# A change to a kernel

A Trainium2 kernel in raw Bass. Each change is traced through the code before it is run; then its result is given, and at the end why.

## The inputs

From the reference program:

~~~python
D_MODEL = 1024
BATCH = 1
SEQ = 512
DEPTH = 1
GRID_W = 64
CTX_LEN = 256
NORM_EPS = 1e-6
N_MOD = 6
NA_HEADS = 16
NA_HEAD_DIM = 64
NA_WIDTH = NA_HEADS * NA_HEAD_DIM
NA_KH = 8
NA_KW = 16
ROPE_BASE = 10000.0
SSD_WIDTH = 2 * D_MODEL
SSD_HEAD_DIM = 64
SSD_HEADS = SSD_WIDTH // SSD_HEAD_DIM
SSD_GROUPS = 4
SSD_STATE = 128
SSD_CONV = 5
SSD_CHUNK = 128
SSD_XBC = SSD_WIDTH + 2 * SSD_GROUPS * SSD_STATE
N_EXPERTS = 16
EXPERT_FF = 2048
EC_CAPACITY_FACTOR = 2
IN_COLS = 3 * NA_WIDTH + SSD_WIDTH + SSD_XBC + 2 * SSD_HEADS + 2 * D_MODEL
DEPTH_2 = 2
HEAD_DIM = 64
N_HEADS = D_MODEL // HEAD_DIM
N_HEADS_A = N_HEADS // 4
N_HEADS_B = N_HEADS // 4
N_HEADS_C = N_HEADS - N_HEADS_A - N_HEADS_B
WIDTH_A = N_HEADS_A * HEAD_DIM
WIDTH_B = N_HEADS_B * HEAD_DIM
WIDTH_C = N_HEADS_C * HEAD_DIM
DIFF_DIM = HEAD_DIM // 2
ROPE_THETA = 500000.0
ROPE_FRACTION = 4
Q_BLOCK = 128
MOBA_BLOCK = 256
MOBA_TOPK = 3
MOBA_Q_CHUNK = 32
SW_BLOCK = 128
CONV_WIDTH = 3
EPS = 1e-6
def setup_inputs(seed=0):
    out = dict(first_inputs(seed))
    for name, value in second_inputs(seed + 1).items():
        if name != "x":
            out[name + "_2"] = value
    return out
def setup_inputs(seed=0):
    import zlib
    import numpy as np
    out = dict(_drawn_inputs(seed))
    spreads = {}
    factors = {'norm_post_ffn': 7.358,
     'na_rpb': 8.0,
     'ssd_d_skip': 3.347,
     'g_mix_2': 3.477,
     'lambda_k1_2': 4.677,
     'lambda_q2_2': 3.232,
     'lambda_k2_2': 3.15,
     'g_diff_2': 5.768,
     'g_ffn_2': 3.087,
     'conv_b_2': 5.911,
     'g_final_2': 2.839}
    for name, (base, spread) in spreads.items():
        noise = np.random.default_rng([zlib.crc32(name.encode()), seed]).standard_normal(out[name].shape)
        drawn = base * np.exp(spread * noise) if base else spread * noise
        out[name] = jnp.asarray(drawn.astype(out[name].dtype))
    for name, factor in factors.items():
        out[name] = (out[name] * factor).astype(out[name].dtype)
    return out
~~~

## The kernel

This version passes the check below. Parts that the changes do not touch are left out, as marked.

~~~python
import math
import numpy as np
import concourse.bass as bass
from concourse import mybir
from contextlib import ExitStack
F32 = mybir.dt.float32
I32 = mybir.dt.int32
ALU = mybir.AluOpType
ACT = mybir.ActivationFunctionType
AX = mybir.AxisListType
EPS = 1e-6
NEG = -1e30
MAGIC = 12582912.0
WSLOT = 2048
CQ, CK, CV, CZ, CX, CB, CC, CDT, CGN, CGS = 0, 1024, 2048, 3072, 5120, 7168, 7680, 8192, 8256, 9280
def shape_constants():
    parts, at, n = [], {}, 0
# ... lines 18 to 20 left out
        at[name] = (n, n + a.shape[1])
        parts.append(a)
        n += a.shape[1]
    def mark(group):
        at[group] = (sum(b - a for g, (a, b) in at.items() if len(g) == 1), n)
# ... lines 26 to 56 left out
    pos = np.where(((p % 64) < 32)[:, None], (t // 64)[None, :], (t % 64)[None, :]).astype(np.float32)
    ang = (pos * inv[p % 16][:, None]).astype(np.float32).astype(np.float64)
# ... lines 59 to 71 left out
    put("iota", np.tile(col[None, :], (128, 1)))
# ... lines 73 to 76 left out
        self.at, self.count, self.final = {}, {}, False
    def restart(self):
        self.count, self.final = {}, True
    def up(self, sem, *keys, by=1):
        v = self.count.get(id(sem), 0) + by
        self.count[id(sem)] = v
        for k in keys:
            assert self.at.setdefault(k, (sem, v)) == (sem, v), k
        return sem, by
    def now(self, sem):
        return sem, self.count.get(id(sem), 1)
    def mark(self, key, sem):
        v = (sem, self.count[id(sem)])
        assert self.at.setdefault(key, v) == v, key
# ... lines 91 to 100 left out
        self.bufs, self.place = bufs, {}
# ... lines 102 to 104 left out
    def take(self, key, among=None):
        free = [k for k in among or range(len(self.bufs)) if k not in self.held]
        k = min(free, key=lambda k: self.taken.get(k, k - 100))
        self.n += 1
        before, self.taken[k], self.user[k], self.place[key] = self.user.get(k), self.n, key, k
        return self.bufs[k], before
    def hold(self, *keys):
        self.held.update(self.place[key] for key in keys)
    def let(self, *keys):
        for key in keys:
# ... lines 115 to 117 left out
    def of(self, key):
        return self.bufs[self.place.get(key, 0)]
# ... lines 120 to 129 left out
def run(steps):
    for _ in steps:
        pass
# ... lines 133 to 135 left out
def build(nc, A, out):
    ctx = ExitStack()
    with ctx:
        arena = ctx.enter_context(nc.sbuf_tensor("arena", [128, 53200], F32))
        psum = ctx.enter_context(nc.psum_tensor("psum", [128, 4096], F32))
        sems = {}
        def S(name):
            if name not in sems:
                sems[name] = ctx.enter_context(nc.semaphore(name))
            return sems[name]
        M = Marks()
        up, at, now, mark = M.up, M.get, M.now, M.mark
        def sb(a, n):
            return arena[:, a:a + n]
        def r3(ap, n):
            return ap.rearrange("p (a b) -> p a b", b=n)
        def bc(ap, n):
            return ap.unsqueeze(2).to_broadcast([ap.shape[0], ap.shape[1], n])
        def rep(ap, n):
            return ap.unsqueeze(1).to_broadcast([ap.shape[0], n, ap.shape[1]])
# ... lines 156 to 162 left out
        at_ = A["at"]
# ... lines 164 to 170 left out
        def con(name):
            return cplace[name]
        consts = place(at_["a"][1])
        csrc = con_load("a", consts)
        ident, ones, sel = con("ident"), con("ones"), con("sel")
        NW = 5
        WR = place(NW * WSLOT)
# ... lines 178 to 183 left out
        BASE = top[0]
# ... lines 185 to 188 left out
        mc = modc.rearrange("p (c j w) -> p c j w", c=4, w=2)
        PS = Pool([psum[:, 512 * i:512 * i + 512] for i in range(8)])
        PALL, PA, PG = list(range(8)), [3, 4, 5, 6, 7], [0, 1, 2]
# ... lines 192 to 195 left out
        W = ring([WR[:, i * WSLOT:(i + 1) * WSLOT] for i in range(NW)])
        slots = list(range(NW))
        def sp_block(sp, key, nk, n, src):
            buf, before = W.take(key, slots)
            if before:
                sp.wait_ge(*at("wfree", before))
            sp.dma_start(r3(buf[:, 0:nk * n], n), src).then_inc(*up(S(f"w_in{W.place[key]}"), ("wfull", key), by=16))
        def sp_cols(sp, nm, src, rows, c0, n, r0=0):
# ... lines 204 to 207 left out
        def wt(nm, kt, n):
            return W.of((nm, kt // 4))[:, (kt % 4) * n:(kt % 4 + 1) * n]
        def open_bank(pe, key, pool):
            bank, before = PS.take(key, pool)
            if before:
                pe.wait_ge(*at("free", before))
            return bank
# ... lines 215 to 234 left out
        def pe_turn(pe, key, pool, tiles, done):
            b = open_bank(pe, key, pool)
            for c, x in enumerate(tiles):
                k, m = x.shape[0], x.shape[1]
                t = pe.transpose(b[0:m, c * k:(c + 1) * k], x, ident[0:k, 0:k])
            t.then_inc(*up(S(done), ("full", key)))
# ... lines 241 to 258 left out
        HT = r3(sb(BASE, 6144), 768)
        PB = BASE + 6144
# ... lines 261 to 334 left out
        def dve_turned(dve, nm, nt, HTd, scale_of, shift_of):
            for j in range(0, 8, 2):
                dve.wait_ge(*at("full", (nm, "HT", j)))
                b = PS.of((nm, "HT", j))[:, 0:nt * 128]
                if shift_of is None:
                    t = dve.tensor_scalar(HTd[:, j, :], b, scale_of(j), None, ALU.mult)
                else:
                    t = dve.tensor_scalar(HTd[:, j, :], b, scale_of(j), shift_of(j), ALU.mult, ALU.add)
                t.then_inc(*up(S("dve_turn"), ("free", (nm, "HT", j)), ("HT", nm, j)))
        def act_turned(act, nm, nt, HTd, scale_of, shift_of):
            for j in range(1, 8, 2):
                act.wait_ge(*at("full", (nm, "HT", j)))
                b = PS.of((nm, "HT", j))[:, 0:nt * 128]
                if shift_of is None:
                    t = act.activation(HTd[:, j, :], b, ACT.Copy, bias=0.0, scale=scale_of(j))
                else:
                    t = act.activation(HTd[:, j, :], b, ACT.Identity, bias=shift_of(j), scale=scale_of(j))
                t.then_inc(*up(S("act_turn"), ("free", (nm, "HT", j)), ("HT", nm, j)))
# ... lines 353 to 440 left out
        ER = bufs(4, 512)
# ... lines 442 to 651 left out
            dve.tensor_copy(ac3[:, :, 32:64], r3(b[:, 192:384], 32)).then_inc(*up(v, ("free", "ac"), ("ac",)))
# ... lines 653 to 1027 left out
        def att_steps(units, turn, values, scores, pre=None):
# ... lines 1029 to 1125 left out
                            dve.scalar_tensor_tensor(out=Sb[:, n:n + kn], in0=PS.of((tag, i, c, p))[:, 0:kn], scalar=u["scale"],
                                                     in1=bias, op0=ALU.mult, op1=ALU.add).then_inc(*up(d, *keys))
# ... lines 1128 to 1171 left out
        def pe_rope_proj(pe, nm, i, src, key, pool):
            b = open_bank(pe, (key, "raw"), pool)
            for kt in range(8):
                if i == 0 and kt % 4 == 0:
                    pe.wait_ge(*at("wfull", (nm, kt // 4)))
                mm = pe.matmul(b, wt(nm, kt, 256)[:, i * 128:(i + 1) * 128], src[:, kt, 0:512], start=kt == 0, stop=kt == 7)
# ... lines 1178 to 1208 left out
        SB = PB + 5120 + 3072 + at_["d"][1] - at_["d"][0]
        assert SB <= FREE
        nsets = []
        for o in (PB, SB):
            nsets.append((r3(sb(o, 1536), 768), r3(sb(o + 1536, 2048), 512), r3(sb(o + 3584, 1536), 256)))
        ntmp = [tuple(sb(PB + 5120 + 1536 * i + 512 * j, 512) for j in range(3)) for i in range(2)]
# ... lines 1215 to 1231 stand in the diff
        nacos, nasin, rna, colmask = con("nacos"), con("nasin"), con("rna"), con("colmask")
# ... lines 1233 to 1239 left out
        def pe_na_proj(pe, n, pool):
            if n == 0:
                pe.wait_ge(*at("dcon"))
            for r in range(4):
                nm, i = ("qk"[r // 2], n), r % 2
                mm = pe_rope_proj(pe, nm, i, HT, ("na", n, r), pool)
# ... lines 1246 to 1251 left out
                if r > 1:
                    b = open_bank(pe, ("kc", n, i), pool)
                    for kt in range(8):
                        mm = pe.matmul(b[:, 0:256], wt(nm, kt, 256)[:, i * 128:(i + 1) * 128], HT[:, kt, 512:768], start=kt == 0, stop=kt == 7)
# ... lines 1256 to 1439 left out
        def pool_branch_na(pool):
            for half in range(2):
                for i in range(4):
                    t = 4 * half + i
# ... lines 1444 to 1451 stand in the diff
        def sp_out1(sp):
# ... lines 1453 to 1457 left out
        def evac_O(e, act, tag, cols, oT_, sem, names, before=()):
# ... lines 1459 to 1469 left out
                t.then_inc(*up(S(sem), ("free", key), (names, j)))
# ... lines 1471 to 1519 left out
        def pool_residual(pool, key, m, before):
            for b in before:
                pool.wait_ge(*b)
            for i in (1, 3):
                pool.wait_ge(*at("mg", key, i))
                pool.tensor_tensor(X[:, i, :], X[:, i, :], m[:, i, :], ALU.add).then_inc(*up(S("pool_res"), ("X", key, i)))
        def act_residual(act, key, junk):
            act_rstd(act, (key, "m"), smx, 4)
            for i in range(4):
# ... lines 1529 to 1535 stand in the diff
            for k in before:
# ... lines 1537 to 1606 stand in the diff
            dve.tensor_tensor(lam4[:, 64:128], lam4[:, 128:192], lam4[:, 192:256], ALU.mult).then_inc(*up(v))
            dve.wait_ge(*now(v))
            dve.tensor_reduce(lamv[:, 0:4], r3(lam4[:, 0:128], 32), AX.X, ALU.add).then_inc(*up(v, ("lamsum",)))
            dve.wait_ge(*at("lamexp"))
            dve.tensor_tensor(lamv[:, 8:10], lamv[:, 6:8], lamv[:, 4:6], ALU.subtract).then_inc(*up(v))
            dve.wait_ge(*now(v))
            dve.wait_ge(*at("gd_in"))
            for l in range(2):
# ... lines 1615 to 1633 stand in the diff
        sv16 = small[:, 144:160]
        gam2 = h2.rearrange("p a b -> p (a b)")[:, 0:1024]
        def pe_router(pe):
            pe_turned(pe, "moe", 4, h2)
            b = open_bank(pe, "logits", PALL)
            pe.wait_ge(*at("wr"))
            for j in (6, 7):
# ... lines 1641 to 1654 stand in the diff
            act.wait_ge(*at("out1_end"))
            act.wait_ge(*at("X", "r1", 2))
# ... lines 1657 to 1663 stand in the diff
            for i in range(4):
                for hf_ in range(2):
                    act.wait_ge(*at("full", ("h2", i, hf_)))
                    act.activation(h2[:, i, hf_ * 512:hf_ * 512 + 512], PS.of(("h2", i, hf_)), ACT.Copy, bias=0.0, scale=1.0).then_inc(
# ... lines 1668 to 1674 stand in the diff
            dve.wait_ge(*now(v))
            dve.tensor_tensor(r3(aff, 16), b, bc(sv16[:, 0:4], 16), ALU.subtract).then_inc(*up(v, ("free", "logits"), ("logmax",)))
            dve.wait_ge(*at("affe"))
            dve.tensor_reduce(sv16[:, 4:8], r3(aff, 16), AX.X, ALU.add).then_inc(*up(v))
# ... lines 1679 to 1681 left out
            dve.tensor_tensor(r3(aff, 16), r3(aff, 16), bc(sv16[:, 4:8], 16), ALU.mult).then_inc(*up(v, ("aff",)))
# ... lines 1683 to 1692 left out
            dve.tensor_tensor_scan(slotT[0:16, :], wrk[0:16, :], wrk[0:16, :], 0.0, ALU.add, ALU.max).then_inc(*up(v))
# ... lines 1694 to 1696 left out
            dve.tensor_scalar(slotT[0:16, :], slotT[0:16, :], -1.0, None, ALU.add).then_inc(*up(v, ("slotT",)))
            dve.wait_ge(*at("full", "slot"))
# ... lines 1699 to 1721 stand in the diff
                b = open_bank(pe, ("xg", m, q_), PALL)
                for kt in range(4):
                    for i in range(4):
                        if q_ == 0 and kt == 0:
                            pe.wait_ge(*at("Pm", m, i))
# ... lines 1727 to 1754 stand in the diff
                for n in range(2):
                    key, d = ("sc", m, i, n), moe[:, i, n * 512:n * 512 + 512]
                    dve.wait_ge(*at("full", key))
                    if m:
                        t = dve.tensor_tensor(d, PS.of(key), d, ALU.add)
                    else:
                        t = dve.tensor_copy(d, PS.of(key))
# ... lines 1762 to 1837 stand in the diff
                if i:
                    act.wait_ge(*now(S("act_msq")))
# ... lines 1840 to 1847 stand in the diff
            o += 512 * nq + 2048
        O2 = r3(sb(o, 4096), 1024); o += 4096
# ... lines 1850 to 1864 stand in the diff
                sp_cols(sp, (nm, L, n), Wi, 1024, c0, 256)
                yield from idle(k)
        def rope2(L, n, r):
            return ("r2", L, n, r)
# ... lines 1869 to 1876 left out
        def pe_proj_2(pe, L, n, pool):
            rot = ROTS[GROUPS[n][3]][2]
            for r in range(4):
# ... lines 1880 to 1883 left out
                mm = pe_rope_proj(pe, nm, i, HT2, rope2(L, n, r), pool)
# ... lines 1885 to 2022 left out
        def pe_mlp(pe, L):
# ... lines 2024 to 2027 left out
            for half in range(2):
                nm = ("dn", L, half)
                banks = [open_bank(pe, (nm, i), PALL) for i in range(4)]
                for g in range(6):
# ... lines 2032 to 2035 left out
                    for i in range(4):
                        for kt in range(4 * g, 4 * g + nk):
                            mm = pe.matmul(banks[i], actT[:, kt, i * 128:(i + 1) * 128], wt(nm, kt, 512), start=kt == 0, stop=kt == 21)
# ... lines 2039 to 2086 left out
        def dve_down(dve, L):
            for half in range(2):
                for i in range(4):
                    key, d = (("dn", L, half), i), X[:, i, half * 512:half * 512 + 512]
                    dve.wait_ge(*at("full", key))
                    dve.tensor_tensor(d, PS.of(key), d, ALU.add).then_inc(*up(S("dve_X"), ("free", key), ("Xd", L, half, i)))
        def act_x_sums(act, key, names):
            for i in range(4):
# ... lines 2095 to 2102 stand in the diff
            return lambda j: gffn2[:, L * 8 + j:L * 8 + j + 1]
        def sp_program(sp):
            slots[:] = range(NW)
# ... lines 2106 to 2113 left out
            slots.append(NW)
# ... lines 2115 to 2128 stand in the diff
                    weave(idle(19), sp_proj_2(sp, L, n + 1), 0.5)
                weave(idle(19), early_sp(sp, L), 0.55)
                run(sp_out_2(sp, L, 6, 2))
# ... lines 2132 to 2178 left out
        def act_program(act):
# ... lines 2180 to 2197 left out
            act_gather(act, 0)
            act_tables(act)
            for m in range(8):
# ... lines 2201 to 2207 stand in the diff
                    if n == 1:
                        act_rstd(act, ("heads", L), small[:, 32:48], 16)
                    weave(act_attention(act, ("b", L, n), units2(L, n), SR2, PT2, s_before2(L, n)), act_proj_2(act, L, n + 1), 0.5)
# ... lines 2211 to 2217 stand in the diff
            act.dma_start(gf, A["g_final"].partition_broadcast(128)).then_inc(*up(S("gf_in"), ("gf",), by=16))
# ... lines 2219 to 2223 left out
        def dve_program(dve):
# ... lines 2225 to 2238 left out
            evac_O(dve, 0, 1, range(8), oT1, "dve_oT", "oT1", [("read", 3)])
            dve_branch_na(dve)
            dve_out1(dve)
# ... lines 2242 to 2254 stand in the diff
                    if n == 1:
# ... lines 2256 to 2259 left out
                run(dve_out_2(dve, L, 6))
                dve.wait_ge(*at("attn_end", L))
# ... lines 2262 to 2268 stand in the diff
            dve_rstd(dve, "end", ssq, 4)
            dve.wait_ge(*now(S("dve_var")))
            dve.wait_ge(*at("gf"))
            for i in range(4):
                dve.scalar_tensor_tensor(out=ob[:, i, :], in0=X[:, i, :], scalar=ssq[:, i:i + 1], in1=gf, op0=ALU.mult, op1=ALU.mult).then_inc(
# ... lines 2274 to 2312 left out
        block = ctx.enter_context(nc.Block())
# ... lines 2314 to 2327 left out
def kernel(**inputs):
# ... lines 2329 to 2331 left out
    arrays, A = {}, {}
    consts, at = shape_constants()
    for name in _INS + ["consts"]:
# ... lines 2335 to 2338 left out
        A[_NAMES.get(name, name)] = nc.dram_tensor(f"in_{name}_dram", a.shape, mybir.dt.from_np(a.dtype), kind="ExternalInput").ap()
# ... lines 2340 to 2344 left out
~~~

## The check

Each version is built for the chip and then run in the instruction-level simulator with its race detector on. The run must end, and the outputs must be finite and agree with the reference within bounds. A version can fail by a data race, a semaphore race, a deadlock, NaN or inf, wrong values, a read of memory that it has not written, or a refusal by the build. The simulator fills memory that was never written with NaN and refuses most reads of bytes that still belong to an earlier tile.

## Change 1, to the kernel above

~~~diff
--- before.py
+++ after.py
@@ -1215,17 +1215,17 @@
         dcon = sb(PB + 8192, at_["d"][1] - at_["d"][0])
         dsrc = con_load("d", dcon)
         yT = r3(sb(PB, 8192), 512)
-        mix = r3(sb(PB, 4096), 1024)
         oT1 = r3(sb(SB, 4096), 512)
         o = SB + 5120
         uT = r3(sb(o, 4096), 512)
         G = r3(sb(o + 4096, 2048), 512)
         O1 = r3(sb(o + 6144, 4096), 1024)
+        mix = r3(sb(o + 6144, 4096), 1024)
         tmpE = [sb(o + 10240, 512), sb(o + 10752, 512)]
         DSLOT = o + 11264
         TOP = 53200 - 3 * WSLOT
         assert DSLOT + WSLOT <= TOP
-        W.bufs += [sb(DSLOT, WSLOT)] + [sb(TOP + WSLOT * i, WSLOT) for i in range(3)]
+        W.bufs += [sb(DSLOT + WSLOT * i, WSLOT) for i in range(4)] + [sb(PB + WSLOT * i, WSLOT) for i in range(4)]
         biasb = [sb(TOP + 896 * i, 896) for i in range(2)]
         SR1 = [sb(TOP + 1792 + 768 * i, 768) for i in range(3)]
         PT1 = [sb(TOP + 4096 + 768 * i, 768) for i in range(2)]
@@ -1444,8 +1444,8 @@
                     pool.wait_ge(*at("gated", "n", half, i))
                     pool.tensor_tensor(uT[:, t, :], uT[:, t, :], tmpE[t % 2], ALU.add).then_inc(*up(S("pool_u"), ("uT", t)))
         X = r3(sb(BASE, 4096), 1024)
-        HT2 = r3(sb(BASE + 4096, 4096), 512)
-        PF = BASE + 8192
+        HTm = r3(sb(SB + 5120, 4096), 512)
+        HT2 = r3(sb(PB, 4096), 512)
         gam1, junk2 = sb(SB, 1024), sb(SB + 1024, 1024)
         ssq = small[:, 128:132]
         smx = small[:, 132:136]
@@ -1529,7 +1529,7 @@
                 if i:
                     act.wait_ge(*now(S("act_xsq")))
                 act_square(act, key, i, junk, [("X", key, i)])
-        def dve_normed(dve, key, xn_, scale_of, shift_of, sums, before=()):
+        def dve_normed(dve, key, xn_, HTd, scale_of, shift_of, sums, before=()):
             dve.wait_ge(*at(*sums))
             dve_rstd(dve, (key, "x"), ssq, 4)
             dve.wait_ge(*now(S("dve_var")))
@@ -1537,70 +1537,70 @@
                 dve.wait_ge(*at(*k))
             for i in (0, 2):
                 dve.tensor_scalar(xn_[:, i, :], X[:, i, :], ssq[:, i:i + 1], None, ALU.mult).then_inc(*up(S("dve_xn"), ("xn", key, i)))
-            dve_turned(dve, key, 4, HT2, scale_of, shift_of)
-        def act_normed(act, key, xn_, scale_of, shift_of, before=()):
+            dve_turned(dve, key, 4, HTd, scale_of, shift_of)
+        def act_normed(act, key, xn_, HTd, scale_of, shift_of, before=()):
             act_rstd(act, (key, "x"), ssq, 4)
             act.wait_ge(*at("rstd", (key, "x")))
             for k in before:
                 act.wait_ge(*at(*k))
             for i in (1, 3):
                 act.activation(xn_[:, i, :], X[:, i, :], ACT.Copy, bias=0.0, scale=ssq[:, i:i + 1]).then_inc(*up(S("act_xn"), ("xn", key, i)))
-            act_turned(act, key, 4, HT2, scale_of, shift_of)
-        tabs = [sb(PF + 512 * i, 512) for i in range(4)]
-        lamv = sb(PF + 2048, 16)
-        gd = sb(PF + 2064, 128)
-        ng = at_["g"][1] - at_["g"][0]
-        gcon = sb(PF + 2192, ng)
+            act_turned(act, key, 4, HTd, scale_of, shift_of)
+        tabs = [sb(BASE + 4096 + 512 * i, 512) for i in range(4)]
+        MS = PB + 4 * WSLOT
+        TS = DSLOT + 4 * WSLOT
+        posf, kk_ = sb(MS, 512), sb(MS + 512, 512)
+        posi = posf.bitcast(I32)
+        wr_, aff = sb(MS + 1024, 128), sb(MS + 1152, 64)
+        slot, iota, m8, inv2 = sb(TS, 64), sb(TS + 64, 64), sb(TS + 128, 8), sb(TS + 136, 2)
+        lamv, gd, lam4 = sb(TS + 144, 16), sb(TS + 160, 128), sb(TS + 288, 256)
+        assert MS + 1216 <= SB and TS + 544 <= 53200
+        gcon = sb(DSLOT + 320, at_["g"][1] - at_["g"][0])
         gsrc = con_load("g", gcon)
-        PX = PF + 2192 + ng
-        scratch = HT2.rearrange("p a b -> p (a b)")
-        posf, posi = scratch[:, 0:512], scratch[:, 2048:2560].bitcast(I32)
-        angb = [scratch[:, 512 * (i + 1):512 * (i + 2)] for i in range(3)]
-        lam4 = scratch[:, 2560:2816]
         inits = [0.8 - 0.6 * math.exp(-0.3 * l) for l in range(2)]
         ROTS = {"d": (tabs[2], tabs[3], con("rd")), "b": (tabs[0], tabs[1], con("rb"))}
         def act_tables(act):
-            for k in (("full", ("xg", 0, 1)), ("full", "logits"), ("h2", 3, 1)):
-                act.wait_ge(*at(*k))
-            act.dma_start(gcon, gsrc).then_inc(*up(S("gcon_in"), ("gcon",), by=16))
+            act.wait_ge(*at("slot"))
+            act.wait_ge(*at("xsq", "r1", 3))
+            act.dma_start(inv2, A["consts"][:, at_["invb"][0]:at_["invb"][0] + 2]).then_inc(*up(S("pos_in"), by=16))
             act.dma_start(posi, A["positions"].rearrange("a n -> (a n)").partition_broadcast(128)).then_inc(*up(S("pos_in"), ("pos",), by=16))
             for i, nme in enumerate(("lambda_q1", "lambda_k1", "lambda_q2", "lambda_k2")):
                 act.dma_start(lam4[:, i * 64:(i + 1) * 64], A[nme].rearrange("a n -> (a n)").partition_broadcast(128)).then_inc(
                     *up(S("lam_in"), ("lam_in", i), by=16))
             act.dma_start(gd, A["g_diff"].rearrange("a n -> (a n)").partition_broadcast(128)).then_inc(*up(S("gd_in"), ("gd_in",), by=16))
-            for n in range(4):
-                act.wait_ge(*at("angle", n))
-                act.activation(tabs[n], angb[2], ACT.Sin, bias=0.0, scale=1.0).then_inc(*up(S("act_tab"), ("tab", n)))
-            act.wait_ge(*at("lamsum"))
-            act.activation(lamv[:, 4:8], lamv[:, 0:4], ACT.Exp, bias=0.0, scale=1.0).then_inc(*up(S("act_tab"), ("lamexp",)))
-        def dve_tables(dve):
+        def act_sines(act, n):
+            act.wait_ge(*at("angle", n))
+            act.activation(tabs[n], tabs[n], ACT.Sin, bias=0.0, scale=1.0).then_inc(*up(S("act_tab"), ("tab", n)))
+            if n == 3:
+                act.wait_ge(*at("lamsum"))
+                act.activation(lamv[:, 4:8], lamv[:, 0:4], ACT.Exp, bias=0.0, scale=1.0).then_inc(*up(S("act_tab"), ("lamexp",)))
+        def dve_angles(dve, n):
             v = S("dve_tab")
-            dve.wait_ge(*at("pos"))
-            dve.wait_ge(*at("gcon"))
-            dve.tensor_copy(posf, posi).then_inc(*up(v))
+            if n == 0:
+                dve.wait_ge(*at("pos"))
+                dve.tensor_copy(posf, posi).then_inc(*up(v))
             C1 = 6.28125
             rest = 2 * math.pi - C1
             C2 = float(np.float32(round(rest * 2 ** 21) / 2 ** 21))
             C3 = float(np.float32(rest - C2))
-            ang, kk_, r_ = angb
-            for n, (inv_, which) in enumerate((("invb", 0), ("invb", 1), ("invd", 0), ("invd", 1))):
+            ang, turn = tabs[n], n % 2 == 0
+            dve.wait_ge(*now(v))
+            dve.tensor_scalar(ang, posf, inv2[:, n // 2:n // 2 + 1], None, ALU.mult).then_inc(*up(v))
+            dve.wait_ge(*now(v))
+            dve.tensor_scalar(kk_, ang, 1.0 / (2 * math.pi), 0.25 if turn else 0.0, ALU.mult, ALU.add).then_inc(*up(v))
+            for step in (ALU.add, ALU.subtract):
                 dve.wait_ge(*now(v))
-                dve.tensor_scalar(ang, posf, con(inv_), None, ALU.mult).then_inc(*up(v))
+                dve.tensor_scalar(kk_, kk_, MAGIC, None, step).then_inc(*up(v))
+            for C in (C1, C2, C3):
                 dve.wait_ge(*now(v))
-                dve.tensor_scalar(kk_, ang, 1.0 / (2 * math.pi), 0.25 if which == 0 else 0.0, ALU.mult, ALU.add).then_inc(*up(v))
-                for step in (ALU.add, ALU.subtract):
-                    dve.wait_ge(*now(v))
-                    dve.tensor_scalar(kk_, kk_, MAGIC, None, step).then_inc(*up(v))
-                if n:
-                    dve.wait_ge(*at("tab", n - 1))
-                for src, C in ((ang, C1), (r_, C2), (r_, C3)):
-                    dve.wait_ge(*now(v))
-                    dve.scalar_tensor_tensor(out=r_, in0=kk_, scalar=-C, in1=src, op0=ALU.mult, op1=ALU.add).then_inc(*up(v))
-                if which == 0:
-                    dve.wait_ge(*now(v))
-                    dve.tensor_scalar(r_, r_, math.pi / 2, None, ALU.add).then_inc(*up(v))
+                dve.scalar_tensor_tensor(out=ang, in0=kk_, scalar=-C, in1=ang, op0=ALU.mult, op1=ALU.add).then_inc(*up(v))
+            if turn:
                 dve.wait_ge(*now(v))
-                dve.tensor_scalar(r_, r_, 3.1415925, -3.1415925, ALU.min, ALU.max).then_inc(*up(v, ("angle", n)))
+                dve.tensor_scalar(ang, ang, math.pi / 2, None, ALU.add).then_inc(*up(v))
+            dve.wait_ge(*now(v))
+            dve.tensor_scalar(ang, ang, 3.1415925, -3.1415925, ALU.min, ALU.max).then_inc(*up(v, ("angle", n)))
+        def dve_lambdas(dve):
+            v = S("dve_tab")
             dve.wait_ge(*at("lam_in", 3))
             dve.tensor_tensor(lam4[:, 0:64], lam4[:, 0:64], lam4[:, 64:128], ALU.mult).then_inc(*up(v))
             dve.wait_ge(*now(v))
@@ -1615,19 +1615,13 @@
                 dve.tensor_scalar(lamv[:, 8 + l:9 + l], lamv[:, 8 + l:9 + l], -inits[l], None, ALU.add).then_inc(*up(v))
                 dve.tensor_scalar(gd[:, 64 * l:64 * l + 64], gd[:, 64 * l:64 * l + 64], 1.0 - inits[l], None, ALU.mult).then_inc(*up(v))
             mark(("tables",), v)
-        o = PX
-        h2 = r3(sb(o, 4096), 1024)
-        moe = r3(sb(o + 4096, 4096), 1024)
-        xgb = [r3(sb(o + 8192 + 1024 * i, 1024), 128) for i in range(2)]
-        yob = [sb(o + 10240 + 1024 * i, 1024) for i in range(2)]
-        Pb = [r3(sb(o + 12288 + 512 * i, 512), 128) for i in range(2)]
-        PTm = [sb(o + 13312 + 512 * i, 512) for i in range(2)]
-        Pg = r3(sb(o + 14336, 512), 128)
-        hidb = [sb(o + 14848 + 512 * i, 512) for i in range(2)]
-        hidTb = [r3(sb(o + 15872 + 2048 * i, 2048), 128) for i in range(2)]
-        o += 19968
-        wr_, aff, slot, iota, m8 = sb(o, 128), sb(o + 128, 64), sb(o + 192, 64), sb(o + 256, 64), sb(o + 320, 8)
-        assert o + 328 <= TOP
+        h2, moe = r3(sb(SB, 4096), 1024), mix
+        Pb, Pg = r3(sb(SB + 4096, 512), 128), r3(sb(SB + 4608, 512), 128)
+        o = SB + 5120
+        xgb, yob = r3(sb(o, 1024), 128), sb(o + 1024, 1024)
+        PTm = [sb(o + 2048 + 512 * i, 512) for i in range(2)]
+        hidT = r3(sb(o + 4096, 2048), 128)
+        hidb = [sb(DSLOT - 1024, 1024), sb(o + 3072, 1024)]
         fsrc = con_load("f", iota)
         ytmp = moe.rearrange("p a b -> p (a b)")
         wrk, slotT = ytmp[:, 0:512], ytmp[:, 512:1024]
@@ -1641,14 +1635,14 @@
                 pe.wait_ge(*at("HT", "moe", j))
             for i in range(4):
                 for kt in range(8):
-                    mm = pe.matmul(b[:, i * 16:(i + 1) * 16], HT2[:, kt, i * 128:(i + 1) * 128], r3(wr_, 16)[:, kt, :], start=kt == 0, stop=kt == 7)
+                    mm = pe.matmul(b[:, i * 16:(i + 1) * 16], HTm[:, kt, i * 128:(i + 1) * 128], r3(wr_, 16)[:, kt, :], start=kt == 0, stop=kt == 7)
             mm.then_inc(*up(S("pe_router"), ("full", "logits")))
             for i in range(4):
                 if i == 0:
                     pe.wait_ge(*at("aff"))
                     pe_turn(pe, "affT", PALL, [aff[:, k * 16:(k + 1) * 16] for k in range(4)], "pe_router")
                 for hf_ in range(2):
-                    pe_turn(pe, ("h2", i, hf_), PALL, [HT2[:, hf_ * 4 + j, i * 128:(i + 1) * 128] for j in range(4)], "pe_turn")
+                    pe_turn(pe, ("h2", i, hf_), PALL, [HTm[:, hf_ * 4 + j, i * 128:(i + 1) * 128] for j in range(4)], "pe_turn")
             pe.wait_ge(*at("slotT"))
             pe_turn(pe, "slot", PALL, [slotT[0:16, i * 128:(i + 1) * 128] for i in range(4)], "pe_router")
         def act_router(act):
@@ -1657,7 +1651,7 @@
             act.wait_ge(*at("X", "r1", 3))
             act.dma_start(iota, fsrc).then_inc(*up(S("iota_in"), ("iota",), by=16))
             act.dma_start(r3(wr_, 16), A["w_router"].rearrange("(k p) e -> p k e", p=128)).then_inc(*up(S("wr_in"), ("wr",), by=16))
-            act_normed(act, "moe", h2, lambda j: mc[:, 3, j, 0:1], lambda j: mc[:, 2, j, 0:1], [("scale", 4, 1), ("mod", 3, 1)])
+            act_normed(act, "moe", h2, HTm, lambda j: mc[:, 3, j, 0:1], lambda j: mc[:, 2, j, 0:1], [("scale", 4, 1), ("mod", 3, 1)])
             act.wait_ge(*at("logmax"))
             act.activation(aff, aff, ACT.Exp, bias=0.0, scale=1.0).then_inc(*up(S("act_router"), ("affe",)))
             act.wait_ge(*at("full", ("moe", "HT", 7)))
@@ -1668,7 +1662,7 @@
                         *up(S("act_h2"), ("free", ("h2", i, hf_)), ("h2", i, hf_)))
         def dve_router(dve):
             v = S("dve_router")
-            dve_normed(dve, "moe", h2, lambda j: mc[:, 3, j, 0:1], lambda j: mc[:, 2, j, 0:1], ("xsq", "r1", 3), [("out1_end",), ("iota",)])
+            dve_normed(dve, "moe", h2, HTm, lambda j: mc[:, 3, j, 0:1], lambda j: mc[:, 2, j, 0:1], ("xsq", "r1", 3), [("out1_end",), ("iota",)])
             b = r3(PS.of("logits")[:, 0:64], 16)
             dve.wait_ge(*at("full", "logits"))
             dve.tensor_reduce(sv16[:, 0:4], b, AX.X, ALU.max).then_inc(*up(v))
@@ -1699,23 +1693,18 @@
             dve.tensor_copy(slot, PS.of("slot")[:, 0:64]).then_inc(*up(v, ("free", "slot"), ("slot",)))
             dve.wait_ge(*now(v))
         def dve_places(dve, m):
-            if m > 1:
-                dve.wait_ge(*at("full", ("xg", m - 2, 1)))
-                dve.wait_ge(*at("Pg", m - 2, 3))
+            if m:
+                dve.wait_ge(*at("full", ("xg", m - 1, 1)))
+                dve.wait_ge(*at("Pg", m - 1, 3))
             for i in range(4):
-                dve.tensor_tensor(r3(Pb[m % 2][:, i, :], 64), bc(slot[:, i * 16 + 2 * m:i * 16 + 2 * m + 2], 64), rep(iota, 2),
+                dve.tensor_tensor(r3(Pb[:, i, :], 64), bc(slot[:, i * 16 + 2 * m:i * 16 + 2 * m + 2], 64), rep(iota, 2),
                                   ALU.is_equal).then_inc(*up(S("dve_P"), ("Pm", m, i)))
-            key = ("xg", m, 0)
-            dve.wait_ge(*at("full", key))
-            if m > 1:
-                dve.wait_ge(*at("upped", m - 2))
-            dve.tensor_copy(xgb[m % 2][:, 0:4, :], r3(PS.of(key), 128)).then_inc(*up(S("dve_xg"), ("free", key), ("xgs", m, 0)))
         def pool_places(pool, m):
             if m:
                 pool.wait_ge(*at("full", ("PT", m - 1)))
             for i in range(4):
                 pool.wait_ge(*at("Pm", m, i))
-                pool.tensor_tensor(r3(Pg[:, i, :], 64), r3(Pb[m % 2][:, i, :], 64), bc(aff[:, i * 16 + 2 * m:i * 16 + 2 * m + 2], 64),
+                pool.tensor_tensor(r3(Pg[:, i, :], 64), r3(Pb[:, i, :], 64), bc(aff[:, i * 16 + 2 * m:i * 16 + 2 * m + 2], 64),
                                    ALU.mult).then_inc(*up(S("pool_Pg"), ("Pg", m, i)))
         def pe_gather(pe, m):
             for q_ in range(2):
@@ -1727,28 +1716,31 @@
                             if m == 0:
                                 pe.wait_ge(*at("h2", i, 1))
                         c0 = (4 * q_ + kt) * 128
-                        mm = pe.matmul(b[:, kt * 128:(kt + 1) * 128], h2[:, i, c0:c0 + 128], Pb[m % 2][:, i, :], start=i == 0, stop=i == 3)
+                        mm = pe.matmul(b[:, kt * 128:(kt + 1) * 128], h2[:, i, c0:c0 + 128], Pb[:, i, :], start=i == 0, stop=i == 3)
                 mm.then_inc(*up(S("pe_xg"), ("full", ("xg", m, q_))))
             for i in range(4):
                 pe.wait_ge(*at("Pg", m, i))
             pe_turn(pe, ("PT", m), PALL, [Pg[:, i, :] for i in range(4)], "pe_turn")
+        def dve_gather(dve, m):
+            key = ("xg", m, 0)
+            dve.wait_ge(*at("full", key))
+            dve.tensor_copy(xgb[:, 0:4, :], r3(PS.of(key), 128)).then_inc(*up(S("dve_xg"), ("free", key), ("xgs", m, 0)))
         def act_gather(act, m):
             key = ("xg", m, 1)
             act.wait_ge(*at("full", key))
-            if m > 1:
-                act.wait_ge(*at("upped", m - 2))
-            act.activation(xgb[m % 2][:, 4:8, :], r3(PS.of(key), 128), ACT.Copy, bias=0.0, scale=1.0).then_inc(*up(S("act_xg"), ("free", key), ("xgs", m, 1)))
+            act.activation(xgb[:, 4:8, :], r3(PS.of(key), 128), ACT.Copy, bias=0.0, scale=1.0).then_inc(*up(S("act_xg"), ("free", key), ("xgs", m, 1)))
             act.wait_ge(*at("full", ("PT", m)))
             if m > 1:
                 act.wait_ge(*at("full", ("sc", m - 2, 3, 1)))
             act.activation(PTm[m % 2], PS.of(("PT", m)), ACT.Copy, bias=0.0, scale=1.0).then_inc(*up(S("act_PT"), ("free", ("PT", m)), ("PTm", m)))
         def pe_scatter(pe, m):
             pe.wait_ge(*at("PTm", m))
+            pe.wait_ge(*at("yo", m, 0))
             pe.wait_ge(*at("yo", m, 1))
             for i in range(4):
                 for n in range(2):
                     b = open_bank(pe, ("sc", m, i, n), PALL)
-                    pe.matmul(b, PTm[m % 2][:, i * 128:(i + 1) * 128], yob[m % 2][:, n * 512:n * 512 + 512], start=True, stop=True).then_inc(
+                    pe.matmul(b, PTm[m % 2][:, i * 128:(i + 1) * 128], yob[:, n * 512:n * 512 + 512], start=True, stop=True).then_inc(
                         *up(S("pe_sc"), ("full", ("sc", m, i, n))))
         def dve_scatter(dve, m):
             for i in range(4):
@@ -1762,76 +1754,100 @@
                     t.then_inc(*up(S("dve_sc"), ("free", key), ("moe", m, i, n)))
         def sp_experts(sp, m):
             def block(key, src, r0, c0):
-                sp_block(sp, key, 4, 512, src[r0:r0 + 512, c0:c0 + 512].rearrange("(k p) n -> p k n", p=128))
-            for s in range(4):
+                sp_block(sp, key, 2, 1024, src[r0:r0 + 256, c0:c0 + 1024].rearrange("(k p) n -> p k n", p=128))
+            for s in range(2):
                 for wn, w in (("g", A["w_exp_gate"]), ("u", A["w_exp_up"])):
-                    for kg in range(2):
+                    for kb in range(4):
                         for j in range(2):
-                            block((("e", m, s, wn, j), kg), w[2 * m + j], kg * 512, s * 512)
+                            block((("e", m, s, wn, j), kb), w[2 * m + j], kb * 256, s * 1024)
+            for kb in range(8):
+                for j in range(2):
+                    block((("d", m, j), kb), A["w_exp_down"][2 * m + j], kb * 256, 0)
+        def pe_pair(pe, names, nkb, lhs, key):
+            banks = [open_bank(pe, (key, n), PALL) for n in range(2)]
+            for kb in range(nkb):
+                for j in range(2):
+                    pe.wait_ge(*at("wfull", (names[j], kb)))
+                for k in range(2):
+                    kt = 2 * kb + k
+                    for n in range(2):
+                        for j in range(2):
+                            w = W.of((names[j], kb))[:, k * 1024 + n * 512:k * 1024 + n * 512 + 512]
+                            mm = pe.matmul(banks[n][64 * j:64 * j + 64, :], lhs[:, kt, 64 * j:64 * j + 64], w, start=kt == 0, stop=kt == 2 * nkb - 1)
+                            keys = [("wfree", (names[j], kb))] if k and n else []
+                            if kt == 2 * nkb - 1 and j:
+                                keys.append(("full", (key, n)))
+                            if keys:
+                                mm.then_inc(*up(S("pe_pair"), *keys))
+                yield kb
+        def pe_hidden_turn(pe, m, s):
             for n in range(2):
-                for kg in range(4):
-                    for j in range(2):
-                        block((("d", m, n, j), kg), A["w_exp_down"][2 * m + j], kg * 512, n * 512)
-        def pe_pair(pe, keys, nkt, lhs, key):
-            b = open_bank(pe, key, PALL)
-            for kt in range(nkt):
-                for j in range(2):
-                    if kt % 4 == 0:
-                        pe.wait_ge(*at("wfull", (keys[j], kt // 4)))
-                    mm = pe.matmul(b[64 * j:64 * j + 64, :], lhs[:, kt, 64 * j:64 * j + 64], wt(keys[j], kt, 512), start=kt == 0, stop=kt == nkt - 1)
-                    if kt % 4 == 3:
-                        mm.then_inc(*up(S("pe_pair"), ("wfree", (keys[j], kt // 4)), ("full", key) if kt == nkt - 1 and j else ("half", key, kt, j)))
+                pe.wait_ge(*at("hid", m, s, n))
+                pe_turn(pe, ("hidT", m, s, n), PALL, [hidb[s][:, n * 512 + j * 128:n * 512 + (j + 1) * 128] for j in range(4)], "pe_turn")
         def pe_experts(pe, m):
-            for s in range(4):
+            for q in range(2):
+                pe.wait_ge(*at("xgs", m, q))
+            for s in range(2):
                 for wn in ("g", "u"):
-                    if s == 0 and wn == "g":
-                        pe.wait_ge(*at("xgs", m, 0))
-                        pe.wait_ge(*at("xgs", m, 1))
-                    pe_pair(pe, [("e", m, s, wn, j) for j in range(2)], 8, xgb[m % 2], ("hid", m, s, wn))
-                if s == 3:
-                    mark(("upped", m), S("pe_pair"))
-                pe.wait_ge(*at("hid", m, s))
-                pe_turn(pe, ("hidT", m, s), PALL, [hidb[s % 2][:, j * 128:(j + 1) * 128] for j in range(4)], "pe_turn")
-                if s == 0 and m:
-                    pe_scatter(pe, m - 1)
-            for n in range(2):
-                if n == 0:
-                    pe.wait_ge(*at("hidT", m, 3))
-                pe_pair(pe, [("d", m, n, j) for j in range(2)], 16, hidTb[m % 2], ("yo", m, n))
-                if n == 0 and m < 7:
+                    run(pe_pair(pe, [("e", m, s, wn, j) for j in range(2)], 4, xgb, ("hid", m, s, wn)))
+                    if s and wn == "g":
+                        pe_hidden_turn(pe, m, 0)
+            if m:
+                pe_scatter(pe, m - 1)
+            for kb in pe_pair(pe, [("d", m, j) for j in range(2)], 8, hidT, ("yo", m)):
+                if kb == 1:
+                    pe_hidden_turn(pe, m, 1)
+                    for s in range(2):
+                        for n in range(2):
+                            pe.wait_ge(*at("hidT", m, s, n))
+                if kb == 5 and m < 7:
                     pe_gather(pe, m + 1)
         def act_experts(act, m):
-            for s in range(4):
-                act.wait_ge(*at("full", ("hid", m, s, "g")))
-                if m or s > 1:
-                    act.wait_ge(*at("full", ("hidT", m - (s < 2), (s - 2) % 4)))
-                act.activation(hidb[s % 2], PS.of(("hid", m, s, "g")), ACT.Silu, bias=0.0, scale=1.0).then_inc(
-                    *up(S("act_hid"), ("free", ("hid", m, s, "g")), ("silu", m, s)))
+            for s in range(2):
+                for n in range(2):
+                    act.wait_ge(*at("full", (("hid", m, s, "g"), n)))
+                    act.activation(hidb[s][:, n * 512:n * 512 + 512], PS.of((("hid", m, s, "g"), n)), ACT.Silu, bias=0.0, scale=1.0).then_inc(
+                        *up(S("act_hid"), ("free", (("hid", m, s, "g"), n)), ("silu", m, s, n)))
+            if m == 1:
+                for n in range(4):
+                    act_sines(act, n)
+            if m < 7:
+                act_gather(act, m + 1)
             for n in range(2):
-                act.wait_ge(*at("full", ("yo", m, n)))
-                if m > 1:
-                    act.wait_ge(*at("full", ("sc", m - 2, 3, 1)))
-                act.activation(yob[m % 2][:, n * 512:n * 512 + 512], PS.of(("yo", m, n)), ACT.Copy, bias=0.0, scale=1.0).then_inc(
-                    *up(S("act_yo"), ("free", ("yo", m, n)), ("yo", m, n)))
-                if n == 0 and m < 7:
-                    act_gather(act, m + 1)
+                key = (("yo", m), n)
+                act.wait_ge(*at("full", key))
+                act.activation(yob[:, n * 512:n * 512 + 512], PS.of(key), ACT.Copy, bias=0.0, scale=1.0).then_inc(
+                    *up(S("act_yo"), ("free", key), ("yo", m, n)))
+        def dve_hidden(dve, m, s):
+            for n in range(2):
+                key = (("hid", m, s, "u"), n)
+                d = hidb[s][:, n * 512:n * 512 + 512]
+                dve.wait_ge(*at("full", key))
+                dve.wait_ge(*at("silu", m, s, n))
+                dve.tensor_tensor(d, d, PS.of(key), ALU.mult).then_inc(*up(S("dve_hid"), ("free", key), ("hid", m, s, n)))
+        def dve_hidden_turn(dve, m, s):
+            for n in range(2):
+                key = ("hidT", m, s, n)
+                dve.wait_ge(*at("full", key))
+                dve.tensor_copy(hidT[:, 8 * s + 4 * n:8 * s + 4 * n + 4, :], r3(PS.of(key), 128)).then_inc(*up(S("dve_hid"), ("free", key), key))
         def dve_experts(dve, m):
-            for s in range(4):
-                key = ("hid", m, s, "u")
-                dve.wait_ge(*at("full", key))
-                dve.wait_ge(*at("silu", m, s))
-                dve.tensor_tensor(hidb[s % 2], hidb[s % 2], PS.of(key), ALU.mult).then_inc(*up(S("dve_hid"), ("free", key), ("hid", m, s)))
-                dve.wait_ge(*at("full", ("hidT", m, s)))
-                if m > 1 and s == 0:
-                    dve.wait_ge(*at("full", ("yo", m - 2, 1)))
-                dve.tensor_copy(hidTb[m % 2][:, 4 * s:4 * s + 4, :], r3(PS.of(("hidT", m, s)), 128)).then_inc(
-                    *up(S("dve_hid"), ("free", ("hidT", m, s)), ("hidT", m, s)))
-                if s == 0 and m:
-                    dve_scatter(dve, m - 1)
             if m < 7:
                 dve_places(dve, m + 1)
+            dve_hidden(dve, m, 0)
+            dve_hidden_turn(dve, m, 0)
+            dve_hidden(dve, m, 1)
+            if m:
+                dve_scatter(dve, m - 1)
+            dve_hidden_turn(dve, m, 1)
+            if m == 1:
+                for n in range(4):
+                    dve_angles(dve, n)
+                dve_lambdas(dve)
+            if m < 7:
+                dve_gather(dve, m + 1)
         def act_moe_end(act):
-            act.wait_ge(*at("full", ("xg", 7, 1)))
+            act.wait_ge(*at("full", (("yo", 7), 1)))
+            act.dma_start(gcon, gsrc).then_inc(*up(S("gcon_in"), ("gcon",), by=16))
             act.dma_start(gam2, gamD[1:2, :].rearrange("a n -> (a n)").partition_broadcast(128)).then_inc(*up(S("gam2_in"), ("gam2",), by=16))
             for i in range(4):
                 act.wait_ge(*at("moe", 7, i, 1))
@@ -1840,8 +1856,7 @@
                 act.activation(h2[:, 1, :], moe[:, i, :], ACT.Square, bias=0.0, scale=1.0, accum_out=small[:, 132 + i:133 + i]).then_inc(
                     *up(S("act_msq"), ("moesq", i)))
             act_residual(act, "r2", h2[:, 1, :])
-        junk3 = sb(TOP - 1024, 1024)
-        o = PX
+        o = PB + 4096
         sets2 = []
         for nq in (8, 4):
             sets2.append((r3(sb(o, 512 * nq), 512), r3(sb(o + 512 * nq, 1024), 512), r3(sb(o + 512 * nq + 1024, 1024), 256)))
@@ -1850,15 +1865,17 @@
         SR2 = [sb(o + 512 * i, 512) for i in range(6)]; o += 3072
         PT2 = [sb(o + 512 * i, 512) for i in range(3)]; o += 1536
         tmp2 = [tuple(sb(o + 1536 * i + 512 * j, 512) for j in range(3)) for i in range(2)]; o += 3072
-        assert o <= TOP - 1024, o
+        assert o <= DSLOT + 320, o
+        junk3 = sb(DSLOT + 320 + 1282, 1024)
+        assert at_["g"][1] - at_["g"][0] <= 1282 and DSLOT + 1602 + 1024 <= DSLOT + 2 * WSLOT
         oT2 = HT2
         GROUPS = [(0, 256, 512, "d", 0, 0), (768, 1024, 1280, "b", 4, 1), (1536, 2048, 2560, "b", 8, 0), (1792, 2304, 2816, "b", 12, 1)]
-        o = PX
+        o = PB + 4096
         actT = r3(sb(o, 11264), 512); o += 11264
         pads3 = [sb(o + 516 * i, 514) for i in range(4)]; o += 2064
         accs3 = [sb(o + 512 * i, 512) for i in range(4)]; o += 2048
         xnb = r3(sb(o, 4096), 1024); o += 4096
-        assert o <= TOP - 1024, o
+        assert o <= DSLOT, o
         def sp_proj_2(sp, L, n):
             Wi = A["w_in_2"][L]
             for nm, c0, k in (("q2", GROUPS[n][0], 2), ("k2", GROUPS[n][1], 2), ("v2", GROUPS[n][2], 4)):
@@ -2095,8 +2112,8 @@
                 if i:
                     act.wait_ge(*now(S("act_xsq")))
                 act_square(act, key, i, junk3, [names + (1, i)])
-        gf = sb(PX, 1024)
-        ob = r3(sb(PX + 1024, 4096), 1024)
+        gf = sb(PB + 4096, 1024)
+        ob = r3(sb(PB + 5120, 4096), 1024)
         def attn_scale(L):
             return lambda j: gmix2[:, L * 8 + j:L * 8 + j + 1]
         def mlp_scale(L):
@@ -2115,14 +2132,14 @@
             for n in range(3):
                 weave(idle(19), sp_na_proj(sp, n + 1), 0.7, 0.0 if n else 3.0)
             weave(idle(19), sp_branch_ssd(sp), 0.7)
-            slots.remove(NW)
-            for k in [("read", 3), ("O", ("att", 3), 15), ("free", (("att", 3), 15, "T", 512)), ("bias_out", ("att", 3), 15)]:
+            for k in [("read", 3), ("O", ("att", 3), 15), ("free", (("att", 3), 15, "T", 512)), ("bias_out", ("att", 3), 15), ("full", (("bs", 1), 3))]:
                 sp.wait_ge(*at(*k))
-            slots.extend(range(NW + 1, NW + 4))
+            slots.extend(range(NW + 1, NW + 8))
             sp_branch_na(sp)
             sp_out1(sp)
             for m in range(8):
                 sp_experts(sp, m)
+            slots[:] = [*range(NW), NW + 2, NW + 3]
             for L in range(2):
                 run(sp_proj_2(sp, L, 0))
                 for n in range(3):
@@ -2201,7 +2218,7 @@
                 act_experts(act, m)
             act_moe_end(act)
             for L in range(2):
-                act_normed(act, ("a", L), O2, attn_scale(L), None, [("tables",)] + ([("full", ("sc", 7, 3, 1)), ("gam2",), ("X", "r2", 3)] if L == 0
+                act_normed(act, ("a", L), O2, HT2, attn_scale(L), None, [("tables",)] + ([("full", ("sc", 7, 3, 1)), ("gam2",), ("X", "r2", 3)] if L == 0
                                                                  else [("full", (("dn", 0, 1), 3))]))
                 run(act_proj_2(act, L, 0))
                 for n in range(3):
@@ -2211,7 +2228,7 @@
                 weave(act_attention(act, ("b", L, 3), units2(L, 3), SR2, PT2, s_before2(L, 3)), act_early(act, L), 0.55)
                 evac_O(act, 1, ("b", L), (6, 7), oT2, "act_oT", f"oTb{L}")
                 act_x_sums(act, ("f", L), ("Xo", L, 6))
-                act_normed(act, ("f", L), xnb, mlp_scale(L), None, [("attn_end", L)])
+                act_normed(act, ("f", L), xnb, HT2, mlp_scale(L), None, [("attn_end", L)])
                 act_mlp(act, L)
                 act_x_sums(act, ("a", L + 1), ("Xd", L))
             act.wait_ge(*at("full", (("dn", 1, 1), 3)))
@@ -2242,13 +2259,13 @@
             dve_residual(dve, "r1", mix, gam1, [at("msq", 3), at("gam1"), at("X_in")])
             dve_router(dve)
             dve_places(dve, 0)
-            dve_tables(dve)
+            dve_gather(dve, 0)
             for m in range(8):
                 dve_experts(dve, m)
             dve_scatter(dve, 7)
             dve_residual(dve, "r2", moe, gam2, [at("moesq", 3), at("gam2")])
             for L in range(2):
-                dve_normed(dve, ("a", L), O2, attn_scale(L), None, ("xsq", "r2" if L == 0 else ("a", L), 3),
+                dve_normed(dve, ("a", L), O2, HT2, attn_scale(L), None, ("xsq", "r2" if L == 0 else ("a", L), 3),
                            [("full", ("sc", 7, 3, 1)), ("X", "r2", 3), ("xsq", "r2", 3)] if L == 0 else [("full", (("dn", 0, 1), 3))])
                 run(dve_proj_2(dve, L, 0))
                 for n in range(3):
@@ -2262,7 +2279,7 @@
                 for k in range(4):
                     dve.memset(pads3[k][:, 0:2], 0.0).then_inc(*up(S("dve_pad0")))
                 mark(("padz", L), S("dve_pad0"))
-                dve_normed(dve, ("f", L), xnb, mlp_scale(L), None, ("xsq", ("f", L), 3), [("attn_end", L)])
+                dve_normed(dve, ("f", L), xnb, HT2, mlp_scale(L), None, ("xsq", ("f", L), 3), [("attn_end", L)])
                 dve_mlp(dve, L)
                 dve_down(dve, L)
             dve.wait_ge(*at("xsq", ("a", 2), 3))
~~~

### Trace

1. Hunks in order.
- `mix` moves from `PB` to `o + 6144` (O1). The ring gains four slots from `DSLOT` and four from `PB`.
- `HTm` is `SB + 5120`, and `HT2` is `PB`. The norm helpers take `HTd`.
- `tabs` moves to `BASE + 4096`; scratch goes to `MS` and `TS`; `gcon` goes to `DSLOT + 320`, loaded in `act_moe_end`.
- The table work becomes `act_sines`, `dve_angles` and `dve_lambdas`, run in pair 1.
- `h2`, `moe`, `xgb`, `yob`, `PTm`, `hidb` and `hidT` move; several become single buffers.
- Expert blocks become 256x1024; `pe_pair` runs two banks; turns, gather and scatter shift.
- Second-model buffers start at `PB + 4096`; `junk3`, `gf` and `ob` move.
- SP adds a wait on `("full", (("bs", 1), 3))`, uses 13 slots, then seven.
- Callers pass `HTm` or `HT2`.

2. Space. With d = `at_["d"][1] - at_["d"][0]`, SB = PB+8192+d and DSLOT = PB+24576+d. `MS + 1216 <= SB` needs d >= 1216. The second-model list is 6144+4096+4096+3072+1536+3072 = 22016 words by the printed sizes, so PB+26112 <= DSLOT+320 also needs d >= 1216. Four constants sit there: two 512-wide rope tables, a 128-wide rotation and `colmask` would make 1216. The widths themselves are left out. `TS + 544 <= 53200` needs DSLOT <= 44464. The old assertion `o <= TOP - 1024` gives BASE + ng <= 13632. With ng = 1282, BASE <= 12350 and DSLOT = BASE+31936 <= 44286, which fits. No excess is shown.

3. Ring. Slots 5 to 8 cover DSLOT to TS; slots 9 to 12 cover PB to MS. `range(NW + 1, NW + 8)` is 6..12, all present. The new area at PB held `yT` and attention set 0. The SP wait on the last `bs` bank comes before any load there. The old waits cover the buffers above `TOP`. This closes for the printed readers; the order inside `bs` is left out.

4. Does `mix` over O1 race? The out1 product reads uT, whose pool writers follow the branch that reads oT1, whose evacuation follows the transposes of O1. The write follows the last read. `HTm` lies on uT, and the xn writes wait on `("out1_end",)` first. `h2` covers `gam1` and `junk2`: DVE waits on `("xsq", "r1", 3)`, and ACT waits on X r1 rows 2 and 3 and on the rstd mark. `wrk` and `slotT` lie on mix rows 0 and 1, whose readers finish before xsq 3.

5. `xgb` starts where `HTm` starts. Its first writer waits for `("full", ("xg", 0, ...))`. That gather waits on `("h2", 3, 1)` by i = 3, so all turns of `HTm` are finished.

6. Weights. SP emits s, wn, kb, j; PE consumes the same order. The key `(("e", 0, 0, "g", 0), 0)` agrees on both sides. A block is 2*1024 = 2048 words. Its last read is k = 1, n = 1, where `wfree` is incremented for each j. On the last block, n = 0, j = 1 signals bank 0 and n = 1, j = 1 signals bank 1. The two experts write partitions 0..63 and 64..127, separate quadrants; the Trainium skill's PSUM page scopes first-matmul clearing to bank and written quadrants, so the interleaved starts keep each other's sums.

7. Banks. After the two `yo` banks open, two turn banks and then xg, xg and PT open before the pair ends: seven in all. The least-recently-taken rule cannot return to an open bank. The scatter's eight banks open before `yo`, and DVE frees them.

8. Single buffers, m = 0, 1, 7. `hidb[s]` lost its wait on `hidT`, but silu waits on `("full", (("hid", m, s, "g"), n))`, a matmul issued after the previous pair's turns. The Trainium skill's TensorE page states that matmuls complete in program order. `hidT` half 0 of pair 1 is written after a turn that follows `yo` of pair 0. `yob` is written after full `yo` of m, later than scatter m-1. `PTm[(m+1) % 2]` waits for `("sc", m - 1, 3, 1)` through `act_gather(m + 1)`. `Pb` waits for xg m and Pg m, 3; `Pg` waits for PT m. For m = 7 the gathers are skipped.

9. Does a cycle arise? DVE at m = 1 runs places(2), hidden 0, turn 0, hidden 1, scatter 0, turn 1, angles, lambdas, gather 2. PE runs g0, u0, g1, turn 0, u1, scatter 0, down with turn 1 at kb 1 and gather at kb 5. ACT runs four silus, the sines, gather 2, yo. The angles need turn 1, which needs no sine. `lamsum` precedes `lamexp` on each side. Gather 2 needs Pm 2, already written. No cycle appears.

10. Tables. `posi` and `posf` share bytes with an exact in-place overlap. Each dependent step has `dve.wait_ge(*now(v))`. Two DMAs share `pos_in`, but `("pos",)` is the full 32. `inv2` needs invb and invd to be adjacent one-column constants; `con(inv_)` was used as a scalar, and the bound 1282 = 1280 + 2 agrees, though the `put` order is left out. ACT's Sin in place waits on `("angle", n)`.

11. Is `gcon` ordered with its readers? The removed `dve.wait_ge(*at("gcon"))` gave that order through `("tables",)`. The load now follows `("full", (("yo", 7), 1))`, which protects weight slot 5, but no printed line waits for `("gcon",)`. `rd` and `rb` are read inside `pe_proj_2`, most of whose body and the attention lines are left out. The point stays open.

12. Second model. Slots 7 and 8 lie at DSLOT+4096..DSLOT+8192, clear of `gcon` and `junk3` (end DSLOT+2626) and of `TS`. `HT2` over slots 9 and 10 is written after `("sc", 7, 3, 1)`. O2 overlaps xgb, yob, PTm and hidb[1], all last read before that same wait. `gam2` is covered by X r2. Seven slots hold the q, k and v groups, which need six at 1024 words per kt group of four.

13. The printed lines show consistent overlays and no cycle. The largest risk is the `gcon` load, whose visible wait was removed. The riskiest access that does close is `hidb` reuse, closed by the wait on the next pair's gate bank. The forecast is a pass, with moderate confidence.

Verdict before the run: it passes the check (chance of passing: 60 in 100).

### Result

The version failed with a data race.

~~~text
RaceCondition: Single-core race (core 0)
READ(arena) without proper synchronization with prior op WRITE(arena) which is DVE instruction #1147, but this READ is only synchronized with DVE instructions through #1146.
Prior Instruction I-15734 : DVE TensorCopy wait:S[pe_turn]>=104 out=[dt.float32@arena_set+36722:[[53200, 128], [1, 512]]] in=[dt.float32@psum_set+1536:[[4096, 128], [1, 512]]]  update:S[dve_hid]++1
Current Instruction I-6275 :  PE Matmult wait:S[w_in10]>=64 out=[dt.float32@psum_set+3584:[[4096, 64], [1, 512]]] in=[dt.float32@arena_set+18098:[[53200, 128], [1, 512]], dt.float32@arena_set+36722:[[53200, 128], [1, 64]]] start_tensor_calc=True stop_tensor_calc=False tile_size=(128, 64) tile_position=(0, 0) 
~~~

## Trying a fix

The write is the DVE copy of the first `hidT` turn: word 36722, 512 words, which is `hidT[:, 0:4, :]`. The read is the down product's opening matmul (`start=kt == 0`): weights at 18098, 64 columns of `hidT`. PE has covered DVE #1146, but the copy is #1147. In `pe_experts` the generator yields `kb == 1` only after kt 0..3 are issued; all `hidT` waits stand behind that yield. A pair's half 0 must be ordered before kb 0, so `("hidT", m, 0, 0)` is awaited ahead of the loop; the later waits still precede kt 4. The change moved the waits too late. The same slip, a reader without its producer's wait, likely holds for `gcon`: its printed DVE wait was removed, so the second model's first `dve_normed` receives it.

~~~diff
--- before.py
+++ after.py
@@ -1795,4 +1795,5 @@
             if m:
                 pe_scatter(pe, m - 1)
+            pe.wait_ge(*at("hidT", m, 0, 0))
             for kb in pe_pair(pe, [("d", m, j) for j in range(2)], 8, hidT, ("yo", m)):
                 if kb == 1:
@@ -2267,5 +2268,5 @@
             for L in range(2):
                 dve_normed(dve, ("a", L), O2, HT2, attn_scale(L), None, ("xsq", "r2" if L == 0 else ("a", L), 3),
-                           [("full", ("sc", 7, 3, 1)), ("X", "r2", 3), ("xsq", "r2", 3)] if L == 0 else [("full", (("dn", 0, 1), 3))])
+                           [("full", ("sc", 7, 3, 1)), ("X", "r2", 3), ("xsq", "r2", 3), ("gcon",)] if L == 0 else [("full", (("dn", 0, 1), 3))])
                 run(dve_proj_2(dve, L, 0))
                 for n in range(3):
~~~

The new PE wait covers the copy of kt 0..3 before their first read. DVE makes that copy after PE's turn 0, which precedes the wait, and before scatter m - 1, so no cycle is added. The `gcon` load is issued in `act_moe_end` and needs nothing from the later norm; PE's projections follow that norm through the transposes. No space changes. The left-out attention lines and overlays of the second model remain the risk of a second, hidden fault. Chance of passing: 77 in 100.

The patched version passed the check.

The run confirms that the `hidT` race is gone and that no deadlock arises; the patched version was not run on a chip. The patch cures the fault by ordering the copy of kt 0..3 before kb 0. Half 0 of `hidT` has two copies, kt 0..3 and kt 4..7, so the try asked for too much where it wrote that half 0 must be ordered before kb 0: the second copy is needed only before kt 4, and the waits after kb 1 cover it. The `gcon` wait rests on a guess at left-out lines; no run tested it alone, so it may be more order than needed.

## Why change 1 failed

The deciding rule comes from the code and the message: a cross-engine read must be ordered after its producer, for example by a wait on that instruction, on a later compute instruction of the same engine, or through another engine. The removed code waited on `("hidT", m, 3)` before its first down `pe_pair`, which covered every slice. The Trainium skill's overview says engines run in parallel and synchronise only through semaphores, so a chip could multiply stale or unwritten data.

The trace in hindsight. Step 9 wrote "down with turn 1 at kb 1" and looked only for a cycle. It did not expand the generator. Step 8 examined `hidT` only for overwriting old data, not for reading new data too early. Placing `yield kb` beside `if kb == 1:` would have shown it.

Step 2 took d as about 1216. The message's addresses give PB = 18098 and SB = 36722 - 9216 = 27506, so d = 1216 and DSLOT = 43890. The assertions still hold, with TS + 544 = 52626. Step 12's overlap holds: O2 is PB+14336 = 32434 to 36530, so it overlaps the end of `Pg`, `xgb`, `yob`, `PTm` and most of `hidb[1]`. Step 4 put `wrk` and `slotT` on mix rows 0 and 1; a row is 1024 words, so both lie on row 0.

Step 11 left the `gcon` order open, and step 13 called it the largest risk. The reported race was not there, and step 13's forecast of a pass was false. The patched version adds a `gcon` wait, so its pass does not show whether the left-out lines already held one.

To carry over. When waits sit in the body of a loop over a generator that issues instructions before each yield, list which operands are read before each wait runs. Check each buffer that one engine writes and another reads for read-after-write as well as for reuse.
